# A change to a kernel

A Trainium2 kernel in raw Bass. Each change is traced through the code before it is run; then its result is given, and at the end why.

## The inputs

From the reference program:

~~~python
D_MODEL = 1024
BATCH = 1
SEQ = 256
DEPTH = 2
POOL_GROUPS = 4
POOL_GROUP_DIM = 64
POOL_WINDOWS = (2, 4, 8, 16)
POOL_DIM = POOL_GROUPS * POOL_GROUP_DIM
ATT_HEADS = 8
HEAD_DIM = 64
ATT_DIM = ATT_HEADS * HEAD_DIM
MOBA_BLOCK = 256
MOBA_TOPK = 3
MOBA_Q_CHUNK = 64
ROPE_THETA = 10000.0
SGU_GROUPS = 4
SGU_GROUP_DIM = 64
SGU_DIM = SGU_GROUPS * SGU_GROUP_DIM
SGU_CHUNK = 128
CONV_DIM = 256
CONV_WIDTH = 31
N_BRANCH = 4
FF_DIM = -(-8 * D_MODEL // (3 * 256)) * 256
IN_DIM = POOL_DIM + 3 * ATT_DIM + 2 * SGU_DIM + 2 * CONV_DIM
EPS = 1e-6
NEG = -1e30
kernel_name = 'hybrid_pool_moba_sgu_conv_gated_block'
_drawn_inputs = setup_inputs
def setup_inputs(seed: int = 0) -> dict:
    key = jax.random.key(seed)
    ks = jax.random.split(key, 32)
    L, D = DEPTH, D_MODEL
    def nrm(k, shape, scale):
        return jax.random.normal(k, shape, jnp.float32) * scale
    x = nrm(ks[0], (BATCH, SEQ, D), 1.0)
    positions = (jax.random.randint(ks[1], (BATCH, 1), 0, 1024) + jnp.arange(SEQ)[None, :]).astype(jnp.int32)
    return {
        'x': x,
        'positions': positions,
        'norm_mix_g': 1.0 + nrm(ks[2], (L, D), 0.05),
        'w_in': nrm(ks[3], (L, D, IN_DIM), D ** -0.5),
        'w_gate': nrm(ks[4], (L, D, N_BRANCH * D), D ** -0.5),
        'b_gate': nrm(ks[5], (L, N_BRANCH * D), 0.1),
        'pool_w': nrm(ks[6], (L, POOL_GROUPS, POOL_GROUP_DIM, POOL_GROUP_DIM), POOL_GROUP_DIM ** -0.5),
        'pool_scale': 1.0 + nrm(ks[7], (L, POOL_DIM), 0.1),
        'sgu_norm_g': 1.0 + nrm(ks[8], (L, SGU_DIM), 0.05),
        'sgu_norm_b': nrm(ks[9], (L, SGU_DIM), 0.02),
        'sgu_w': nrm(ks[10], (L, SGU_GROUPS, SGU_CHUNK, SGU_CHUNK), SGU_CHUNK ** -0.5),
        'sgu_b': 1.0 + nrm(ks[11], (L, SGU_GROUPS, SGU_CHUNK), 0.1),
        'conv_w': nrm(ks[12], (L, CONV_WIDTH, CONV_DIM), CONV_WIDTH ** -0.5),
        'conv_b': nrm(ks[13], (L, CONV_DIM), 0.02),
        'conv_norm_g': 1.0 + nrm(ks[14], (L, CONV_DIM), 0.05),
        'conv_norm_b': nrm(ks[15], (L, CONV_DIM), 0.02),
        'w_proj_a': nrm(ks[16], (L, POOL_DIM, D), POOL_DIM ** -0.5),
        'w_proj_b': nrm(ks[17], (L, ATT_DIM, D), ATT_DIM ** -0.5),
        'w_proj_c': nrm(ks[18], (L, SGU_DIM, D), SGU_DIM ** -0.5),
        'w_proj_d': nrm(ks[19], (L, CONV_DIM, D), CONV_DIM ** -0.5),
        'w_o': nrm(ks[20], (L, D, D), D ** -0.5),
        'norm_ffn_g': 1.0 + nrm(ks[21], (L, D), 0.05),
        'w_ffn_in': nrm(ks[22], (L, D, 2 * FF_DIM), D ** -0.5),
        'w_ffn_out': nrm(ks[23], (L, FF_DIM, D), FF_DIM ** -0.5),
        'final_norm_g': 1.0 + nrm(ks[24], (D,), 0.05),
    }
def setup_inputs(seed=0):
    import zlib
    import numpy as np
    out = dict(_drawn_inputs(seed))
    spreads = {}
    factors = {'sgu_norm_g': 3.877,
     'sgu_norm_b': 8.0,
     'conv_b': 3.351,
     'conv_norm_b': 6.914,
     'conv_norm_g': 3.013}
    for name, (base, spread) in spreads.items():
        noise = np.random.default_rng([zlib.crc32(name.encode()), seed]).standard_normal(out[name].shape)
        drawn = base * np.exp(spread * noise) if base else spread * noise
        out[name] = __import__('jax').numpy.asarray(drawn.astype(out[name].dtype))
    for name, factor in factors.items():
        out[name] = (out[name] * factor).astype(out[name].dtype)
    return out
~~~

## The kernel

This version passes the check below. Parts that the changes do not touch are left out, as marked.

~~~python
from contextlib import ExitStack
import numpy as np
import concourse.bass as bass
from concourse import mybir
ALU = mybir.AluOpType
ACT = mybir.ActivationFunctionType
AX = mybir.AxisListType
F32 = mybir.dt.float32
F32R = mybir.dt.float32r
BF16 = mybir.dt.bfloat16
I32 = mybir.dt.int32
P = 128
# ... lines 13 to 15 left out
HEAD_DIM = 64
ROPE_THETA = 10000.0
PAD = 16
RING = 3
UC = 256
W_IN_UNITS = (("q", 256), ("q", 512), ("k", 768), ("k", 1024), ("sgu_v", 2048), ("glu_gate", 2560),
# ... lines 22 to 74 left out
def build(nc, T, out, inv_freq, inv_count):
    L, D, IN_DIM = T["w_in"].shape
    S = T["x"].shape[1]
    FF = T["w_ffn_out"].shape[1]
    KT = D // P
    TT = S // P
# ... lines 81 to 84 left out
    with ExitStack() as ctx:
        def sb(name, shape, dt=F32):
            return ctx.enter_context(nc.sbuf_tensor(name, shape, dt))
        def sem(name):
            return ctx.enter_context(nc.semaphore(name))
        raw = [sb(f"raw{s}", [P, 8 * UC]) for s in range(RING)]
        w_hi = [sb(f"w_hi{s}", [P, 8 * UC], F32R) for s in range(RING)]
        w_lo = [sb(f"w_lo{s}", [P, 8 * UC], F32R) for s in range(RING)]
# ... lines 93 to 95 left out
        act_hi, act_lo = act2[:, :, 0, :], act2[:, :, 1, :]
# ... lines 97 to 131 left out
        gains = sb("gains", [P, 2 * L * KT])
# ... lines 133 to 142 left out
        ident = sb("ident", [P, P])
# ... lines 144 to 149 left out
        ifreq = sb("ifreq", [P, 1])
# ... lines 151 to 161 left out
        banks = ctx.enter_context(nc.psum_tensor("bank", [P, 8, 512], F32))
        bank = [banks[:, b, :] for b in range(8)]
        raw_full = [sem(f"raw_full{s}") for s in range(RING)]
        raw_claimed = sem("raw_claimed")
        swap_claimed = sem("swap_claimed")
        hi_ready = [sem(f"hi_ready{s}") for s in range(RING)]
        lo_ready = [sem(f"lo_ready{s}") for s in range(RING)]
        w_used = [sem(f"w_used{s}") for s in range(RING)]
# ... lines 170 to 195 left out
        act_hi_ready = sem("act_hi_ready")
        act_lo_ready = sem("act_lo_ready")
# ... lines 198 to 224 left out
        madd_done = sem("madd_done")
        ffhi_ready = sem("ffhi_ready")
        fflo_ready = sem("fflo_ready")
        mats_seen = sem("mats_seen")
        rows_in = [sem(f"rows_in{l}") for l in range(L)]
        mats_in = [sem(f"mats_in{l}") for l in range(L)]
        params_free = sem("params_free")
# ... lines 232 to 240 stand in the diff
        icnt_in = sem("icnt_in")
        gfin_in = sem("gfin_in")
        g_ready = sem("g_ready")
        pre_const = sem("pre_const")
        tail_chain = sem("tail_chain")
        ssq_ready = sem("ssq_ready")
        base_ready = sem("base_ready")
# ... lines 248 to 253 left out
        def free_at(l, b, what, after=False):
# ... lines 255 to 257 left out
        def kview(t):
            return t[:, :].rearrange("p (k n) -> p k n", n=UC)
        def wide(t):
            return t[:, :].rearrange("p (k n) -> p k n", n=D)
        def low(b):
            return bank[b][:, :].rearrange("p (f s) -> p f s", f=2)
        def conv_m(w):
            return (conv_p if w % 4 < 2 else conv_n)[:, w % 2, :]
        def across(t):
            return t[:, :].rearrange("p (k n) -> p k n", n=512)
        def quarter_of(owner, dp):
            return owner[:, dp % 2, 512 * (dp // 2):512 * (dp // 2) + 512]
        def gate_bias(branch, h):
            return bias_bufs[2][:, 512 * h:512 * h + 512] if branch == 3 else bias_bufs[h]
        def merged(dp):
            return gates[:, 2 * dp:2 * dp + 2, :].rearrange("p f s -> p (f s)")
        def main(b):
            return banks[:, b:b + 2, 0:S]
        def corr(b):
            return banks[:, b:b + 2, S:2 * S]
        x_nat = gates[:, 0:8, :].rearrange("p k s -> p (k s)").rearrange("p (t d) -> p t d", t=TT)
        g_fin = gates[:, 8:12, :].rearrange("p k s -> p (k s)")
        o_nat = gates[:, 16:24, :].rearrange("p k s -> p (k s)").rearrange("p (t d) -> p t d", t=TT)
        pos_i = gates[:, 8, :].bitcast(I32)
        posf, ang, turns = (gates[:, a:b, :] for a, b in ((9, 10), (10, 11), (11, 13)))
        junk = gates[:, 24:32, :].rearrange("p k s -> p (k s)").rearrange("p (h n) -> p h n", h=4)
        def load_x(queue, i):
            cs = slice(i * 2 * P, (i + 1) * 2 * P)
            queue.dma_start(x_nat[:, :, cs], T["x"][0].rearrange("(t p) d -> p t d", p=P)[:, :, cs])\
                .then_inc(x_in[i], 16)
        def load_quarter(queue, u, i):
            c0, ks = W_IN_UNITS[u][1], slice(2 * i, 2 * i + 2)
            queue.dma_start(kview(raw[u])[:, ks, :],
                            T["w_in"][0].rearrange("(k p) n -> p k n", p=P)[:, ks, c0:c0 + UC])\
                .then_inc(quarter_in[u][i] if i < 3 else raw_full[u], 16)
        def load_rows(queue, l):
            for name, (r0, k) in ROWS.items():
                src = T[name][l]
# ... lines 296 to 300 left out
        def load_mats(queue, l):
            queue.dma_start(ws_nat[:, :, :], T["sgu_w"][l].rearrange("g t s -> t g s")).then_inc(mats_in[l], 16)
            queue.dma_start(ln_g[:, :], T["sgu_norm_g"][l].partition_broadcast(P)).then_inc(mats_in[l], 16)
            queue.dma_start(ln_b[:, :], T["sgu_norm_b"][l].partition_broadcast(P)).then_inc(mats_in[l], 16)
            for g in range(4):
                half = slice(64 * (g % 2), 64 * (g % 2) + 64)
                queue.dma_start(sgu_bias[half, g // 2, :], T["sgu_b"][l, g].partition_broadcast(64))\
                    .then_inc(mats_in[l], 16)
                queue.dma_start(pool_w[half, g // 2, half], T["pool_w"][l, g]).then_inc(mats_in[l], 16)
# ... lines 310 to 314 left out
        def _(sp):
            def load(l, slot, use, src, n=UC):
                sp.wait_ge(lo_ready[slot], l * USES + use + 1)
                sp.sem_inc(raw_claimed, 1)
                sp.dma_start(raw[slot][:, :].rearrange("p (k n) -> p k n", n=n), src)\
                    .then_inc(raw_full[slot], 16)
            def swap(l, i):
                sp.wait_ge(bank_free[i], free_at(l, i, f"unit{i}", True))
                sp.sem_inc(swap_claimed, 1)
                src = qk[:, 2 * i:2 * i + 2, :]
                for half in range(2):
                    for head in range(2):
                        a, b = 64 * head + 32 * half, 64 * head + 32 * (1 - half)
                        sp.dma_start(swapped[a:a + 32, 2 * i:2 * i + 2, :], src[b:b + 32, :, :])\
                            .then_inc(swap_in[i], 16)
            def cols(w, l, c0):
                return w[l].rearrange("(k p) n -> p k n", p=P)[:, :, c0:c0 + UC]
            def part_k(w, l, kh, c0):
                return w[l].rearrange("(h k p) n -> h p k n", p=P, h=2)[kh, :, :, c0:c0 + 512]
            def load_bias(l, branch, h):
                if branch == 3:
                    buf, n = 2, 2 * 512
                    sp.wait_ge(s_done, (l + 1) * 2 * HP)
                else:
                    buf, n = h, 512
                    nth = GATE_BRANCH.index(branch)
                    if nth:
                        for u in (U_GATE + 4 * (nth - 1) + 2 * h, U_GATE + 4 * (nth - 1) + 2 * h + 1):
                            sp.wait_ge(bank_free[u % 4], free_at(l, u % 4, f"unit{u}", True))
                    elif h == 0:
                        sp.wait_ge(bank_free[2], free_at(l, 2, "unit6", True))
                    else:
                        sp.wait_ge(wst_done, l + 1)
                c0 = branch * D + 512 * h
                sp.dma_start(bias_bufs[buf][:, 0:n], T["b_gate"][l][c0:c0 + n].partition_broadcast(P))\
                    .then_inc(bias_in[buf], 16)
            def down(l, r0):
                return T["w_ffn_out"][l].rearrange("(j k p) n -> j p k n", p=P, k=2)[r0]
            def ffn_load(l, kind, j, slot, use):
                if kind == "G":
                    load(l, slot, use, T["w_ffn_in"][l].rearrange("(k p) (h j n) -> h j p k n", p=P, h=2, n=UC)[0, j])
                elif kind == "U":
                    load(l, slot, use, T["w_ffn_in"][l].rearrange("(k p) (h j n) -> h j p k n", p=P, h=2, n=UC)[1, j])
                else:
# ... lines 359 to 375 stand in the diff
                    if u in BIAS_LOADS:
                        load_bias(l, *BIAS_LOADS[u])
                    if u < U_GATE and W_IN_UNITS[u][0] in ("v0", "v1"):
                        load(l, slot, use, part_k(T["w_in"], l, u - 7, 1280), n=512)
                    elif u < U_GATE:
                        load(l, slot, use, cols(T["w_in"], l, W_IN_UNITS[u][1]))
                    elif gate_of(u):
                        branch, j = gate_of(u)
                        load(l, slot, use, part_k(T["w_gate"], l, j % 2, branch * D + j // 2 * 512), n=512)
                    elif u in (U_PROJ_A, U_PROJ_C, U_PROJ_D):
                        w = T["w_proj_" + {U_PROJ_A: "a", U_PROJ_C: "c", U_PROJ_D: "d"}[u]]
                        load(l, slot, use, w[l].rearrange("(k p) n -> p k n", p=P), n=D)
                    elif u < U_WO:
                        load(l, slot, use, T["w_proj_b"][l].rearrange("(j k p) n -> j p k n", p=P, k=2)[u - U_PROJ_B],
                             n=D)
                    else:
                        kh, c = divmod(u - U_WO, 2)
                        load(l, slot, use, part_k(T["w_o"], l, kh, c * 512), n=512)
                ffn_load(l, "G", 0, U_FFN % RING, U_FFN // RING)
                ffn_load(l, "U", 0, (U_FFN + 1) % RING, (U_FFN + 1) // RING)
                with sp.Fori(0, FF_ITERS) as it:
# ... lines 397 to 404 left out
            sp.wait_ge(x_ready, x_at(L, 0, -1))
            sp.dma_start(g_fin, T["final_norm_g"].partition_broadcast(P)).then_inc(gfin_in, 16)
            sp.wait_ge(out_act, 1)
            store(sp, 0)
            for t in range(TT):
                sp.wait_ge(out_dve, t + 1)
                store(sp, 2 + t)
            sp.wait_ge(out_done, 16 * 2 * TT)
        @block.gpsimd
        def _(pool):
            nc.gpsimd.memset(zeros[:, :], 0.0).then_inc(pre_const, 1)
            nc.gpsimd.memset(ident[:, :], 0.0).then_inc(pre_const, 1)
            pool.wait_ge(pre_const, 2)
            nc.gpsimd.affine_select(out=ident[:, :], in_=ident[:, :], compare_op=ALU.not_equal, fill=1.0,
                                    base=0, pattern=[[-1, P]], channel_multiplier=1).then_inc(pre_const, 1)
            nc.gpsimd.memset(ones[:, :], 1.0).then_inc(pre_const, 1)
            nc.gpsimd.memset(causal[:, :], 0.0)
            nc.gpsimd.memset(conv_h[:, :, :], 0.0)
            nc.gpsimd.memset(pool_w[:, :, :], 0.0)
            nc.gpsimd.memset(xa[:, :, 0:PAD], 0.0).then_inc(pre_const, 1)
            pool.wait_ge(pre_const, 5)
            nc.gpsimd.tensor_copy(ident16[:, :], ident[:, :])
            nc.gpsimd.affine_select(out=causal[:, :], in_=causal[:, :], compare_op=ALU.is_ge, fill=NEG,
# ... lines 428 to 434 stand in the diff
            n = [0]
            def link(l, ins):
                n[0] += 1
                ins.then_inc(pool_chain, 1)
                pool.wait_ge(pool_chain, n[0])
            def conv_taps2(l, w0, w1):
                for w in range(w0, w1):
                    pool.wait_ge(conv_mul, l * CW + w + 1)
                    tmp = conv_m(w)
                    if w == 0:
                        cb = ROWS["conv_b"][0] + 1
                        ins = nc.gpsimd.tensor_tensor(conv_a[:, 1, :], tmp, par[:, cb:cb + 1].to_broadcast([P, S]),
                                                      ALU.add)
                    else:
                        pool.wait_ge(conv_tap2, l * CW + w)
                        ins = nc.gpsimd.tensor_tensor(conv_a[:, 1, :], conv_a[:, 1, :], tmp, ALU.add)
                    ins.then_inc(conv_tap2, 1)
            for l in range(L):
# ... lines 453 to 463 left out
                link(l, nc.gpsimd.tensor_tensor(s2[:, :, 1:E], xa[:, :, 1:E], xa[:, :, 0:E - 1], ALU.add))
                link(l, nc.gpsimd.tensor_tensor(s4[:, :, 4:E], s2[:, :, 4:E], s2[:, :, 2:E - 2], ALU.add))
                link(l, nc.gpsimd.tensor_tensor(s8[:, 8:E], s4[:, 1, 8:E], s4[:, 1, 4:E - 4], ALU.add))
                link(l, nc.gpsimd.tensor_tensor(s16[:, 16:E], s8[:, 16:E], s8[:, 8:E - 8], ALU.add))
                for g, total in enumerate((s2[:, 0], s4[:, 0], s8, s16)):
                    half = slice(64 * (g % 2), 64 * (g % 2) + 64)
                    link(l, nc.gpsimd.tensor_tensor(pooled[half, g // 2, :], total[half, PAD:E],
                                                    icnt[half, g // 2, :], ALU.mult))
                nc.gpsimd.tensor_tensor(pooled[:, :, :], pooled[:, :, :], xa[:, :, PAD:E], ALU.subtract)\
                    .then_inc(pooled_ready, 1)
                conv_taps2(l, POOL_TAPS_FIRST, CW)
                for i in range(8):
                    dp = i % 4
                    b, which = (4 + dp, "C") if i < 4 else (dp, "B")
                    pool.wait_ge(bank_free[b], free_at(l, b, which, True))
                    m = gates[:, 2 * dp:2 * dp + 2, :].rearrange("p f s -> p (f s)")
                    nc.gpsimd.tensor_tensor(m, m, mtmp[:, i % 2, :], ALU.add).then_inc(madd_done, 1)
# ... lines 481 to 491 stand in the diff
                act.sem_inc(w_used[s], 1)
            for b in range(4):
                act.sem_inc(bank_free[b], 1)
            def copy(o, i):
                return nc.scalar.activation(o, i, ACT.Copy)
            def split(l, slot, use):
                act.wait_ge(raw_full[slot], (l * USES + use + 1) * 16)
                act.wait_ge(w_used[slot], l * USES + use + 1)
                copy(w_hi[slot][:, :], raw[slot][:, :]).then_inc(hi_ready[slot], 1)
            def xg_hi(l, n, i):
                act.wait_ge(x_ready, x_at(l, n, i))
                for f in range(2):
                    k = 2 * i + f
                    last = nc.scalar.activation(act_hi[:, k, :], x_res[:, k, :], ACT.Copy,
                                                scale=gains[:, l * KT + n * L * KT + k:l * KT + n * L * KT + k + 1])
                last.then_inc(act_hi_ready, 1)
# ... lines 508 to 511 left out
            def rms_copy(l, n):
                b, what = (6, "R1") if n == 0 else (7, "R2")
                act.wait_ge(rms_done, l * 2 + (n + 1))
                copy(rms_b[:, 0, :], bank[b][:, 0:S]).then_inc(bank_free[b], 1)
            def unit_done(l, u):
                act.wait_ge(w_used[u % RING], l * USES + (u // RING + 2))
            def evac(l, u):
                b = u % 4
                if u < 4:
                    unit_done(l, u)
                    copy(qk[:, 2 * u:2 * u + 2, :], low(b)).then_inc(bank_free[b], 1)
                elif u == 4:
                    unit_done(l, u)
                    act.wait_ge(diag_ready, l * 2 + 1)
                    for t in range(TT):
                        last = nc.scalar.activation(zv[:, t, :], low(b)[:, t, :], ACT.Gelu_apprx_tanh,
                                                    scale=rms_t[:, t:t + 1])
# ... lines 529 to 534 left out
                elif u == 5:
                    act.wait_ge(bank_free[b], free_at(l, b, "unit5", True))
                    nc.scalar.activation(glu_t[:, :, :], glu_t[:, :, :], ACT.Tanh, scale=0.5).then_inc(glu_ready, 1)
# ... lines 538 to 547 left out
                elif u in (U_GATE_D + 2, U_WO):
                    for i in (0, 1) if u < U_WO else (2, 3):
                        act.wait_ge(mt_done, l * 4 + i + 1)
                        copy(y_hi[:, 2 * i:2 * i + 2, :], low(4 + i)).then_inc(act_hi_ready, 1)
# ... lines 552 to 566 left out
            def misc(l, u):
# ... lines 568 to 584 left out
                if u == 7:
                    act.wait_ge(wst_done, l + 1)
                    copy(wsT[:, :, :], bank[6][:, :].rearrange("p (g s) -> p g s", g=4)).then_inc(bank_free[6], 1)
# ... lines 588 to 596 left out
                if u - 1 in ATT:
                    hp = ATT.index(u - 1)
                    act.wait_ge(rden_ready, l * HP + hp + 1)
                    for i in range(2):
                        for q, (a, b) in enumerate(((0, P), (P, 3 * P))):
                            c = 2 * q + i
                            last = nc.scalar.activation(probs[:, i, a:b], probs[:, i, a:b], ACT.Copy,
                                                        scale=rden[:, c:c + 1])
                    last.then_inc(probs_ready, 1)
                if u - 2 in ATT:
                    hp = ATT.index(u - 2)
                    for i in range(2):
                        act.wait_ge(pt_done, l * 2 * HP + 2 * hp + i + 1)
                        copy(probsT[:, i, :], bank[6 + i][:, 0:3 * P]).then_inc(bank_free[6 + i], 1)
                if u - 3 in ATT:
                    hp = ATT.index(u - 3)
                    act.wait_ge(pv_done, l * HP + hp + 1)
                    copy(y_hi[:, 2 + hp, :], bank[6][:, 0:S]).then_inc(yhi_ready, 1)
                if u == 14:
                    act.wait_ge(yc_ready, l + 1)
                    copy(y_hi[:, 6:8, :], yc_f).then_inc(yhi_ready, 1)
                if u == 16:
                    act.wait_ge(pool_done, l + 1)
                    for f in range(2):
                        c = ROWS["pool_scale"][0] + f
                        last = nc.scalar.activation(ya_f[:, f, :], bank[7][:, f * S:(f + 1) * S], ACT.Copy,
                                                    scale=par[:, c:c + 1])
                    last.then_inc(bank_free[7], 1)
                    act.wait_ge(bank_free[7], free_at(l, 7, "pool", True))
                    copy(y_hi[:, 0:2, :], ya_f).then_inc(yhi_ready, 1)
                if u == 22:
                    act.wait_ge(ct2_done, l + 1)
                    for f in range(2):
                        last = nc.scalar.activation(yd_f[:, f, :], bank[5][:, f * S:(f + 1) * S], ACT.Identity,
                                                    scale=half_cn[:, f:f + 1], bias=half_cn[:, 2 + f:3 + f])
# ... lines 632 to 634 left out
                if u == 24:
                    act.wait_ge(yd_ready, l + 1)
                    copy(y_hi[:, 8:10, :], yd_f[:, :, :]).then_inc(yhi_ready, 1)
                if u in ACT_TAPS:
                    w0 = sum(ACT_TAPS[v] for v in ACT_TAPS if v < u)
                    for w in range(w0, w0 + ACT_TAPS[u]):
# ... lines 641 to 646 left out
                        nc.scalar.activation(conv_m(w), src, ACT.Copy, scale=par[:, c:c + 1])\
                            .then_inc(conv_mul, 1)
            def ffn_corr(l, slot, use, j, up, first=False):
# ... lines 650 to 653 left out
                copy(o[:, 0, :], c[:, 0, :])
                act.wait_ge(w_used[slot], l * USES + (use + 2))
                copy(o[:, 1, :], c[:, 1, :]).then_inc(corr_copied, 1)
# ... lines 657 to 659 left out
            def ffn_hi(l, even, j):
                act.wait_ge(ffa_ready, l * FF_STEPS + (j + 1))
                copy(ff_hi[:, 0 if even else 1, :, :], ff_a).then_inc(ffhi_ready, 1)
            def quarter(u, i):
                act.wait_ge(quarter_in[u][i] if i < 3 else raw_full[u], 16)
                act.wait_ge(w_used[u], 1)
                copy(kview(w_hi[u])[:, 2 * i:2 * i + 2, :], kview(raw[u])[:, 2 * i:2 * i + 2, :])\
                    .then_inc(quarter_hi[u] if i < 3 else hi_ready[u], 1)
            def first_x(i):
                act.wait_ge(xt_done, i + 1)
# ... lines 670 to 676 stand in the diff
            act.wait_ge(gains_ready, 1)
            first_x(0)
            first_x(1)
            quarter(0, 1)
            for i in (2, 3):
                quarter(0, i)
# ... lines 683 to 689 stand in the diff
                for i in range(4):
                    act.wait_ge(act_lo_ready, i + 1)
                    nc.scalar.activation(sq[:, 2 * i:2 * i + 2, :], low(4 + i), ACT.Square).then_inc(sq_done, 1)
                keep_x(3)
            first_norm()
            for l in range(L):
                if l > 0:
                    split(l, 0, 0)
# ... lines 698 to 700 left out
                    split(l, 1, 0)
# ... lines 702 to 705 left out
                    split(l, 2, 0)
                for u in range(U_FFN):
# ... lines 708 to 710 left out
                    if not urgent:
                        split(l, (u + 3) % RING, (u + 3) // RING)
                    evac(l, u)
                    misc(l, u)
                    if urgent:
                        split(l, (u + 3) % RING, (u + 3) // RING)
                ffn_corr(l, U_FFN % RING, U_FFN // RING, 0, False, True)
                split(l, (U_FFN + 3) % RING, (U_FFN + 3) // RING)
# ... lines 719 to 738 left out
            def last_square(n):
# ... lines 740 to 742 left out
                else:
                    act.wait_ge(w_used[(UNITS - 1) % RING], L * USES + 1)
                nc.scalar.activation(junk[:, dp, :], bank[4 + dp][:, :], ACT.Square, accum_out=ssq[:, dp:dp + 1])\
                    .then_inc(ssq_ready, 1)
            def root(t):
                act.wait_ge(ssq_ready, 2 * t + 2)
                act.wait_ge(base_ready, t + 1)
                nc.scalar.activation(st[:, 4 + t:5 + t], ssq[:, 2 + t:3 + t], ACT.Sqrt, scale=1.0 / D,
                                     bias=st[:, t:t + 1]).then_inc(root_ready, 1)
            def scaled_half(t):
# ... lines 753 to 755 left out
                nc.scalar.activation(o, o, ACT.Copy, scale=st[:, 2 + t:3 + t]).then_inc(out_act, 1)
# ... lines 757 to 767 left out
        def _(pe):
# ... lines 769 to 772 left out
            def weights(l, slot, use):
                pe.wait_ge(lo_ready[slot], l * USES + use + 2)
            def bank_wait(l, b, what):
                pe.wait_ge(bank_free[b], free_at(l, b, what))
            def unit(l, slot, b, a_hi=act_hi, a_lo=act_lo):
                hi, lo = kview(w_hi[slot]), kview(w_lo[slot])
                for f in range(2):
                    fs = slice(f * P, f * P + P)
                    for k in range(KT):
# ... lines 782 to 799 stand in the diff
                for t in range(TT):
                    ts = slice(t * P, t * P + P)
                    for k in range(KT):
                        o = low(b)[:, t, :]
                        nc.tensor.matmul(o, act_hi[:, k, ts], hi[:, k, :], start=(k == 0), stop=False)
                        nc.tensor.matmul(o, act_hi[:, k, ts], lo[:, k, :], start=False, stop=False)
                        last = nc.tensor.matmul(o, act_lo[:, k, ts], hi[:, k, :], start=False, stop=(k == KT - 1))
                last.then_inc(w_used[slot], 1)
            def unit_tokens(slot, half, out_banks, tile=None):
                hi, lo = across(w_hi[slot]), across(w_lo[slot])
                for t in range(TT):
                    ts, o = slice(t * P, t * P + P), bank[out_banks[t]][:, :]
                    for k in range(4):
                        kk = 4 * half + k
                        nc.tensor.matmul(o, act_hi[:, kk, ts], hi[:, k, :], start=(kk == 0), stop=False)
                        nc.tensor.matmul(o, act_hi[:, kk, ts], lo[:, k, :], start=False, stop=False)
                        last = nc.tensor.matmul(o, act_lo[:, kk, ts], hi[:, k, :], start=False, stop=(kk == KT - 1))
                    if tile is not None and half == 1 and t == 0:
                        last.then_inc(tile, 1)
                last.then_inc(w_used[slot], 1)
            def unit_wo(slot, kh, c):
                hi, lo = across(w_hi[slot]), across(w_lo[slot])
                for f in range(4):
                    fs = slice(f * P, f * P + P)
                    for k in range(4):
                        kk = 4 * kh + k
                        last = mm3(low(2 * c + f // 2)[:, f % 2, :], hi[:, k, fs], lo[:, k, fs], y_hi[:, kk, :],
# ... lines 827 to 829 left out
                last.then_inc(w_used[slot], 1)
            def proj_rows(slot, b0, in_hi, in_lo, first, last_k, done=None, order=range(4), free=None):
                hi, lo = wide(w_hi[slot]), wide(w_lo[slot])
# ... lines 833 to 845 left out
                last.then_inc(w_used[slot], 1)
            def merged_turn(l, h):
                pe.wait_ge(merged_ready, l * 4 + 2 * h + 2)
                for j in range(2):
                    b = 4 + 2 * h + j
                    bank_wait(l, b, "T")
# ... lines 852 to 857 left out
            def ffn_half(slot, b, f, ks):
                hi, lo, fs = kview(w_hi[slot]), kview(w_lo[slot]), slice(f * P, f * P + P)
# ... lines 860 to 865 left out
            def unit_rows(slot, e, last_k, done=None):
                hi, lo = wide(w_hi[slot]), wide(w_lo[slot])
# ... lines 868 to 875 left out
                last.then_inc(w_used[slot], 1)
# ... lines 877 to 891 left out
            def misc(l, u):
# ... lines 893 to 938 left out
                if u == 13:
# ... lines 940 to 942 left out
                    for g in range(4):
                        for t in range(TT):
                            c0 = (g // 2) * S + t * P
# ... lines 946 to 948 left out
                if u - 3 in ATT:
                    hp = ATT.index(u - 3)
                    for i in range(2):
                        pe.wait_ge(bank_free[6 + i], free_at(l, 6 + i, f"PT{hp}", True))
                        o = bank[6][64 * i:64 * i + 64, :]
                        c0 = (2 * hp + i) * HEAD_DIM
# ... lines 955 to 966 left out
                if u == 21:
# ... lines 968 to 970 left out
                    for t in range(TT):
                        for f in range(2):
                            last = nc.tensor.transpose(bank[5][:, t * 256 + f * P:t * 256 + (f + 1) * P],
                                                       conv_a[:, f, t * P:(t + 1) * P], ident[:, :])
                    last.then_inc(ct1_done, 1)
                if u == 22:
                    bank_wait(l, 5, "cT2")
                    pe.wait_ge(bank_free[5], free_at(l, 5, "cT1", True))
                    for t in range(TT):
                        for f in range(2):
                            last = nc.tensor.transpose(bank[5][:, f * S + t * P:f * S + (t + 1) * P],
                                                       conv_n[:, t, f * P:(f + 1) * P], ident[:, :])
                    last.then_inc(ct2_done, 1)
            def ffn_in(l, slot, use, b, j):
# ... lines 985 to 987 left out
                ffn_half(slot, b, 1, range(KT)).then_inc(w_used[slot], 1)
# ... lines 989 to 999 left out
                                        U_PROJ_B + 1: ("B", 4, 0, 2), U_PROJ_D: ("D", 8, 4, 3)}[u]
                pe.wait_ge(ylo_ready, l * 3 + ready)
                first, complete = u != U_PROJ_B + 1, u != U_PROJ_B
                proj_rows(u % RING, b0, y_hi[:, k0:k0 + 2, :], y_lo[:, k0:k0 + 2, :], first, complete, done=pj_done if complete and which != "D" else None,
                          order=ORDER_A if which == "A" else range(4), free=(l, which) if first else None)
            def warm(n):
                for _ in range(n):
                    nc.tensor.matmul(bank[3][:, 0:P], zeros[:, :], zeros[:, :], start=True, stop=True)
            def first_x(i):
                pe.wait_ge(x_in[i], 16)
                for f in range(2):
                    for t in range(TT):
                        k = 2 * i + f
                        last = nc.tensor.transpose(low(4 + i)[:, f, t * P:(t + 1) * P], x_nat[:, t, k * P:(k + 1) * P],
                                                   ident[:, :])
                last.then_inc(xt_done, 1)
            def quarter(u, i):
                if i < 3:
# ... lines 1018 to 1031 stand in the diff
            pe.wait_ge(gains_ready, 1)
# ... lines 1033 to 1039 stand in the diff
            for l in range(L):
                for u in range(U_WO):
                    if l == 0 and u < 2:
                        if u == 1:
                            for i in range(4):
                                last = quarter(1, i)
                            last.then_inc(w_used[1], 1)
# ... lines 1047 to 1049 left out
                    if u == 7:
                        for t in range(TT):
                            bank_wait(l, V_BANK[t], f"unit{7 + t}")
                    elif gate_of(u):
                        branch, h, nth, bt = pair_of(u)
                        if gate_of(u)[1] % 2 == 0:
                            for t in range(TT):
# ... lines 1057 to 1061 left out
                    elif u < N_IN and W_IN_UNITS[u][0] in ("v0", "v1"):
# ... lines 1063 to 1065 left out
                    elif u < N_IN and W_IN_UNITS[u][0] == "sgu_v":
# ... lines 1067 to 1074 left out
                for j in range(4):
                    u, (kh, c) = U_WO + j, divmod(j, 2)
                    weights(l, u % RING, u // RING)
                    pe.wait_ge(act_lo_ready, l * 12 + (4 + 2 * kh + 2))
# ... lines 1079 to 1087 left out
                for i in range(2):
                    pe.wait_ge(act_lo_ready, l * 12 + (8 + i + 1))
# ... lines 1090 to 1096 left out
                pe.wait_ge(act_lo_ready, l * 12 + (8 + 2 + 1))
# ... lines 1098 to 1100 left out
                pe.wait_ge(act_lo_ready, l * 12 + (8 + 3 + 1))
                ffn_half(g, 0, 0, (6, 7)).then_inc(half_done, 1)
                ffn_half(g, 0, 1, (6, 7)).then_inc(w_used[g], 1)
# ... lines 1104 to 1107 left out
                ffn_half(up, 2, 1, (6, 7)).then_inc(w_used[up], 1)
# ... lines 1109 to 1111 left out
                for dp in range(4) if l < L - 1 else TURN_ORDER:
                    b = 4 + dp
                    pe.wait_ge(bank_free[b], free_at(l, b, {4: "stat2", 7: "R2"}.get(b, "T"), True))
# ... lines 1115 to 1134 left out
        def _(dve):
            dve.sem_inc(lo_ready[0], 1)
# ... lines 1137 to 1160 left out
            def split(l, slot, use):
                dve.wait_ge(hi_ready[slot], l * USES + use + 1)
                V.tensor_tensor(w_lo[slot][:, :], raw[slot][:, :], w_hi[slot][:, :].bitcast(F32), ALU.subtract)\
                    .then_inc(lo_ready[slot], 1)
            def x_update(l, n, i):
                xv = x_res[:, 2 * i:2 * i + 2, :]
                if n == 0:
                    V.tensor_tensor(xv, low(4 + i), xv, ALU.add).then_inc(x_ready, 1)
                else:
                    V.scalar_tensor_tensor(xv, low(i), 0.5, xv, ALU.mult, ALU.add).then_inc(x_ready, 1)
            def y_wait(l, i):
                if i < 3:
                    dve.wait_ge(ydp_done, (l - 1) * 3 + (i + 1))
                else:
                    dve.wait_ge(w_used[(UNITS - 1) % RING], l * USES + 1)
            def xg_lo(l, n, i):
                dve.wait_ge(act_hi_ready, l * 12 + (8 * n + i + 1))
# ... lines 1178 to 1182 left out
                last.then_inc(act_lo_ready, 1)
            def square_sum(l, n, i):
                dve.wait_ge(sq_done, l * 8 + (4 * n + i + 1))
                link(l, V.tensor_tensor(sq[:, 0:2, :], sq[:, 0:2, :], sq[:, 2 * i:2 * i + 2, :], ALU.add))
                if i == 3:
                    V.tensor_tensor(sq[:, 0, :], sq[:, 0, :], sq[:, 1, :], ALU.add).then_inc(ssum_ready, 1)
            def norm_scale(l, n):
                b, what = (7, "stat1") if n == 0 else (4, "stat2")
                dve.wait_ge(stat_done, l * 2 + (n + 1))
                V.tensor_scalar(st[:, 0:2], bank[b][:, 0:2], 1.0 / D, EPS, ALU.mult, ALU.add).then_inc(bank_free[b], 1)
# ... lines 1193 to 1199 left out
            def unit_done(l, u):
                dve.wait_ge(w_used[u % RING], l * USES + (u // RING + 2))
# ... lines 1202 to 1204 left out
            def conv_taps(l, w0, w1):
                for w in range(w0, w1):
# ... lines 1207 to 1212 left out
                    else:
                        dve.wait_ge(conv_tap, l * CW + w)
                        ins = V.scalar_tensor_tensor(conv_a[:, 0, :], src, par[:, c:c + 1], conv_a[:, 0, :],
                                                     ALU.mult, ALU.add)
                    ins.then_inc(conv_tap, 1)
            def misc(l, u):
                rope = 4 if l == 0 else 3
                if rope <= u < rope + 4:
# ... lines 1221 to 1230 left out
                    V.tensor_tensor(dst, dst, r, ALU.add).then_inc(rope_ready, 1)
# ... lines 1232 to 1251 left out
                if u == 8:
# ... lines 1253 to 1265 left out
                    V.tensor_tensor(zv[:, :, :], zv[:, :, :],
                                    ln_b[:, :].unsqueeze(1).to_broadcast([P, TT, 256]), ALU.add).then_inc(vn_ready, 1)
# ... lines 1268 to 1391 left out
            def merge_d(l, i):
# ... lines 1393 to 1396 left out
                V.tensor_tensor(m, m, g, ALU.add).then_inc(merged_ready, 1)
            def merged_lo(l, i):
                dve.wait_ge(act_hi_ready, l * 12 + (4 + i + 1))
                V.tensor_tensor(y_lo[:, 2 * i:2 * i + 2, :], low(4 + i), y_hi[:, 2 * i:2 * i + 2, :].bitcast(F32),
                                ALU.subtract).then_inc(act_lo_ready, 1)
                dve.wait_ge(act_lo_ready, l * 12 + (4 + i + 1))
                dve.sem_inc(bank_free[4 + i], 1)
            def ffn_gate(l, slot, use, j, first=False):
                dve.wait_ge(w_used[slot], l * USES + (use + 2))
                dve.wait_ge(corr_copied, l * 2 * FF_STEPS + (2 * j + 1))
                V.tensor_tensor(ff_g, ff_g, main(0), ALU.add).then_inc(bank_free[0], 1)
# ... lines 1408 to 1411 left out
            def ffn_up(l, slot, use, j, first=False):
                dve.wait_ge(silu_done, l * FF_STEPS + (j + 1))
                V.tensor_tensor(ff_g, ff_g, rms_b[:, :, :].to_broadcast([P, 2, S]), ALU.mult).then_inc(ffs_ready, 1)
                dve.wait_ge(w_used[slot], l * USES + (use + 2))
                dve.wait_ge(corr_copied, l * 2 * FF_STEPS + (2 * j + 2))
                V.tensor_tensor(ff_u, ff_u, main(2), ALU.add).then_inc(bank_free[2], 1)
# ... lines 1418 to 1422 left out
            def ffn_lo(l, even, j):
                e = 0 if even else 1
                dve.wait_ge(ffhi_ready, l * FF_STEPS + (j + 1))
                V.tensor_tensor(ff_lo[:, e, :, :], ff_a, ff_hi[:, e, :, :].bitcast(F32), ALU.subtract)\
                    .then_inc(fflo_ready, 1)
            dve.wait_ge(pre_pe, 1)
            V.tensor_copy(gains[:, 0:L * KT], bank[0][:, 0:L * KT]).then_inc(gains_ready, 1)
            dve.wait_ge(gains_ready, 1)
            def quarter(u, i):
                if i < 3:
                    dve.wait_ge(quarter_hi[u], i + 1)
                else:
                    dve.wait_ge(hi_ready[u], 1)
                ks = slice(2 * i, 2 * i + 2)
                V.tensor_tensor(kview(w_lo[u])[:, ks, :], kview(raw[u])[:, ks, :], kview(w_hi[u])[:, ks, :].bitcast(F32),
                                ALU.subtract).then_inc(quarter_lo[u] if i < 3 else lo_ready[u], 1)
            magic = 1.5 * 2.0 ** 23
            turn = [0]
            def chain(ins):
                turn[0] += 1
# ... lines 1443 to 1454 stand in the diff
            quarter(0, 1)
            for i in (2, 3):
                quarter(0, i)
# ... lines 1458 to 1472 stand in the diff
                c3 = float(np.float32(2 * np.pi - c1 - c2))
                rest = ang.to_broadcast([P, 2, S])
                for c in (c1, c2, c3):
                    chain(V.scalar_tensor_tensor(angles[:, :, :], turns, -c, rest, ALU.mult, ALU.add))
                    rest = angles[:, :, :]
# ... lines 1478 to 1484 stand in the diff
                if l > 0:
                    split(l, 0, 0)
                    for i in range(4):
                        y_wait(l, i)
                        x_update(l, 0, i)
                        if i >= 1:
                            xg_lo(l, 0, i - 1)
                    xg_lo(l, 0, 3)
                    split(l, 1, 0)
                    for i in range(1, 4):
                        square_sum(l, 0, i)
                    split(l, 2, 0)
                for u in range(U_FFN):
# ... lines 1498 to 1503 left out
                    if u != U_WO + 2:
                        split(l, (u + 3) % RING, (u + 3) // RING)
                norm_scale(l, 1)
                ffn_gate(l, U_FFN % RING, U_FFN // RING, 0, True)
                split(l, (U_FFN + 3) % RING, (U_FFN + 3) // RING)
                ffn_up(l, (U_FFN + 1) % RING, (U_FFN + 1) // RING, 0, True)
                ffn_lo(l, True, 0)
                def ffn_unit(l, base_u, use0, it, c):
                    ahead = c + 2
                    split(l, (base_u + ahead) % RING, use0 + ((base_u + ahead) // RING - base_u // RING))
# ... lines 1514 to 1535 left out
            def base(t):
                V.tensor_scalar(st[:, t:t + 1], ssq[:, t:t + 1], 1.0 / D, EPS, ALU.mult, ALU.add).then_inc(base_ready, 1)
# ... lines 1538 to 1562 left out
def kernel(**inputs):
# ... lines 1564 to 1568 left out
    arrays, T = {}, {}
    for name in _INS:
        a = _np.ascontiguousarray(inputs[name])
        arrays[f"in_{name}"] = a
        T[name] = nc.dram_tensor(f"in_{name}", a.shape, _mybir.dt.from_np(a.dtype), kind="ExternalInput").ap()
    S = inputs["x"].shape[1]
# ... lines 1575 to 1589 left out
~~~

## The check

Each version is built for the chip and then run in the instruction-level simulator with its race detector on. The run must end, and the outputs must be finite and agree with the reference within bounds. A version can fail by a data race, a semaphore race, a deadlock, NaN or inf, wrong values, a read of memory that it has not written, or a refusal by the build. The simulator fills memory that was never written with NaN and refuses most reads of bytes that still belong to an earlier tile.

## Change 1, to the kernel above

~~~diff
--- before.py
+++ after.py
@@ -232,9 +232,13 @@
         dve_chain = sem("dve_chain")
         pool_chain = sem("pool_chain")
         x_in = [sem(f"x_in{i}") for i in range(4)]
+        half_in = sem("half_in")
+        half_hi = sem("half_hi")
         gain_in = sem("gain_in")
         ffn_gain_in = sem("ffn_gain_in")
         gains_ready = sem("gains_ready")
+        first_hi = sem("first_hi")
+        first_lo = sem("first_lo")
         pos_in = sem("pos_in")
         ifreq_in = sem("ifreq_in")
         turns_chain = sem("turns_chain")
@@ -359,17 +363,21 @@
                     load(l, slot, use, down(l, j), n=D)
             load_quarter(sp, 0, 0)
             load_x(sp, 1)
-            load_quarter(sp, 0, 2)
+            load_quarter(sp, 0, 1)
             load_x(sp, 3)
             load_quarter(sp, 0, 3)
             for i in range(4):
                 load_quarter(sp, 1, i)
+            c0, w_rows = W_IN_UNITS[2][1], T["w_in"][0].rearrange("(k p) n -> p k n", p=P)
+            for h, landed in enumerate((half_in, raw_full[2])):
+                ks = slice(4 * h, 4 * h + 4)
+                sp.dma_start(kview(raw[2])[:, ks, :], w_rows[:, ks, c0:c0 + UC]).then_inc(landed, 16)
             sp.dma_start(pos_i, T["positions"].to_broadcast([P, S])).then_inc(pos_in, 16)
             sp.dma_start(ifreq[:, :], inv_freq).then_inc(ifreq_in, 16)
             for l in range(L):
                 for u in range(U_FFN):
                     slot, use = u % RING, u // RING
-                    if l == 0 and u < 2:
+                    if l == 0 and u < 3:
                         continue
                     if 6 <= u <= 9:
                         swap(l, u - 6)
@@ -428,7 +436,9 @@
                                     base=0, pattern=[[-1, P]], channel_multiplier=1).then_inc(pre_const, 1)
             pool.sem_inc(madd_done, 1)
             pool.wait_ge(params_free, 1)
+            pool.wait_ge(raw_full[2], 16)
             load_rows(pool, 0)
+            pool.wait_ge(raw_full[0], 16 * 2)
             pool.dma_start(icnt[:, :, :], inv_count).then_inc(icnt_in, 16)
             pool.dma_start(gain_rows[FFN_GAINS:FFN_GAINS + L * KT, :], T["norm_ffn_g"].rearrange("l (r p) -> (l r) p", p=P))\
                 .then_inc(ffn_gain_in, 16)
@@ -481,11 +491,11 @@
             assert n[0] == L * POOL_CHAIN_PER_LAYER
         @block.scalar
         def _(act):
-            load_x(act, 0)
             act.dma_start(gain_rows[0:L * KT, :], T["norm_mix_g"].rearrange("l (r p) -> (l r) p", p=P))\
                 .then_inc(gain_in, 16)
+            load_x(act, 0)
             load_x(act, 2)
-            load_quarter(act, 0, 1)
+            load_quarter(act, 0, 2)
             for s in (1, 2):
                 act.sem_inc(lo_ready[s], 1)
             for s in range(RING):
@@ -670,7 +680,16 @@
                 for f in range(2):
                     k = 2 * i + f
                     last = nc.scalar.activation(act_hi[:, k, :], low(4 + i)[:, f, :], ACT.Copy, scale=gains[:, k:k + 1])
+                    if k == 0:
+                        last.then_inc(first_hi, 1)
                 last.then_inc(act_hi_ready, 1)
+            def unit2_halves():
+                hi = kview(w_hi[2])
+                act.wait_ge(half_in, 16)
+                act.wait_ge(w_used[2], 1)
+                copy(hi[:, 0:4, :], kview(raw[2])[:, 0:4, :]).then_inc(half_hi, 1)
+                act.wait_ge(raw_full[2], 16)
+                copy(hi[:, 4:8, :], kview(raw[2])[:, 4:8, :]).then_inc(hi_ready[2], 1)
             act.wait_ge(pre_const, 4)
             copy(junk[:, 0, 0:1], ones[:, 0:1])
             quarter(0, 0)
@@ -683,7 +702,7 @@
                 first_x(i)
             for i in range(4):
                 quarter(1, i)
-            split(0, 2, 0)
+            unit2_halves()
             def keep_x(i):
                 copy(x_res[:, 2 * i:2 * i + 2, :], low(4 + i)).then_inc(bank_free[4 + i], 1)
             def first_norm():
@@ -782,18 +801,18 @@
                         last = mm3(low(b)[:, f, :], hi[:, k, fs], lo[:, k, fs], a_hi[:, k, :], a_lo[:, k, :],
                                    k == 0, k == KT - 1)
                 last.then_inc(w_used[slot], 1)
-            def unit_pair(slot, b, i, a_hi=act_hi, a_lo=act_lo):
+            def unit_pair(slot, b, ks, a_hi=act_hi, a_lo=act_lo):
                 hi, lo = kview(w_hi[slot]), kview(w_lo[slot])
                 for f in range(2):
                     fs = slice(f * P, f * P + P)
-                    for k in (2 * i, 2 * i + 1):
+                    for k in ks:
                         last = mm3(low(b)[:, f, :], hi[:, k, fs], lo[:, k, fs], a_hi[:, k, :], a_lo[:, k, :],
                                    k == 0 and f == 0, k == KT - 1, skip=True)
                 return last
             def unit_early(slot, b, ready):
                 for i in range(KT // 2):
                     pe.wait_ge(act_lo_ready, ready + (i + 1))
-                    last = unit_pair(slot, b, i)
+                    last = unit_pair(slot, b, (2 * i, 2 * i + 1))
                 last.then_inc(w_used[slot], 1)
             def unit_natural(slot, b):
                 hi, lo = kview(w_hi[slot]), kview(w_lo[slot])
@@ -1018,14 +1037,19 @@
                     pe.wait_ge(quarter_lo[u], i + 1)
                 else:
                     weights(0, u, 0)
-                return unit_pair(u, u, i)
+                if (u, i) == (0, 0):
+                    pe.wait_ge(first_lo, 1)
+                    unit_pair(0, 0, (0,))
+                    pe.wait_ge(act_lo_ready, 1)
+                    return unit_pair(0, 0, (1,))
+                return unit_pair(u, u, (2 * i, 2 * i + 1))
             pe.wait_ge(pre_const, 1)
             warm(34)
             pe.wait_ge(pre_const, 3)
-            first_x(0)
             pe.wait_ge(gain_in, 16)
             nc.tensor.transpose(bank[0][:, 0:L * KT], gain_rows[0:L * KT, :], ident[0:L * KT, 0:L * KT])\
                 .then_inc(pre_pe, 1)
+            first_x(0)
             first_x(1)
             first_x(2)
             warm(12)
@@ -1033,7 +1057,8 @@
             for i in range(4):
                 if i == 1:
                     first_x(3)
-                pe.wait_ge(act_lo_ready, i + 1)
+                if i > 0:
+                    pe.wait_ge(act_lo_ready, i + 1)
                 last = quarter(0, i)
             last.then_inc(w_used[0], 1)
             pe.wait_ge(pre_const, 6)
@@ -1443,12 +1468,24 @@
                 ins.then_inc(turns_chain, 1)
                 dve.wait_ge(turns_chain, turn[0])
             def first_x(i):
-                dve.wait_ge(act_hi_ready, i + 1)
                 for f in range(2):
                     k = 2 * i + f
+                    if k == 0:
+                        dve.wait_ge(first_hi, 1)
+                    else:
+                        dve.wait_ge(act_hi_ready, i + 1)
                     last = V.scalar_tensor_tensor(act_lo[:, k, :], low(4 + i)[:, f, :], gains[:, k:k + 1],
                                                   act_hi[:, k, :].bitcast(F32), ALU.mult, ALU.subtract)
+                    if k == 0:
+                        last.then_inc(first_lo, 1)
                 last.then_inc(act_lo_ready, 1)
+            def unit2_halves():
+                hi, lo, whole = kview(w_hi[2]), kview(w_lo[2]), kview(raw[2])
+                dve.wait_ge(half_hi, 1)
+                V.tensor_tensor(lo[:, 0:4, :], whole[:, 0:4, :], hi[:, 0:4, :].bitcast(F32), ALU.subtract)
+                dve.wait_ge(hi_ready[2], 1)
+                V.tensor_tensor(lo[:, 4:8, :], whole[:, 4:8, :], hi[:, 4:8, :].bitcast(F32), ALU.subtract)\
+                    .then_inc(lo_ready[2], 1)
             quarter(0, 0)
             first_x(0)
             first_x(1)
@@ -1458,15 +1495,6 @@
                 first_x(i)
             for i in range(4):
                 quarter(1, i)
-            dve.wait_ge(pos_in, 16)
-            chain(V.tensor_copy(posf[:, 0, :], pos_i))
-            dve.wait_ge(ifreq_in, 16)
-            chain(V.tensor_scalar(ang[:, 0, :], posf[:, 0, :], ifreq[:, 0:1], None, ALU.mult))
-            V.tensor_scalar(turns[:, 0, :], ang[:, 0, :], 1.0 / (2 * np.pi), None, ALU.mult)
-            chain(V.tensor_scalar(turns[:, 1, :], ang[:, 0, :], 1.0 / (2 * np.pi), 0.25, ALU.mult, ALU.add))
-            chain(V.tensor_scalar(turns, turns, magic, None, ALU.add))
-            chain(V.tensor_scalar(turns, turns, magic, None, ALU.subtract))
-            dve.wait_ge(pre_const, 6)
             def reduce_angles():
                 c1 = 6.28125
                 c2 = float(np.float32(np.round((2 * np.pi - c1) * 2 ** 20) / 2 ** 20))
@@ -1478,7 +1506,16 @@
                 chain(V.tensor_scalar(angles[:, 0, :], angles[:, 0, :], 3.1415925, -3.1415925, ALU.min, ALU.max))
                 chain(V.tensor_scalar(angles[:, 1, :], angles[:, 1, :], 0.5 * np.pi, 3.1415925, ALU.add, ALU.min))
                 V.tensor_scalar(angles[:, 1, :], angles[:, 1, :], -3.1415925, None, ALU.max).then_inc(angles_ready, 1)
-            split(0, 2, 0)
+            unit2_halves()
+            dve.wait_ge(pos_in, 16)
+            chain(V.tensor_copy(posf[:, 0, :], pos_i))
+            dve.wait_ge(ifreq_in, 16)
+            chain(V.tensor_scalar(ang[:, 0, :], posf[:, 0, :], ifreq[:, 0:1], None, ALU.mult))
+            V.tensor_scalar(turns[:, 0, :], ang[:, 0, :], 1.0 / (2 * np.pi), None, ALU.mult)
+            chain(V.tensor_scalar(turns[:, 1, :], ang[:, 0, :], 1.0 / (2 * np.pi), 0.25, ALU.mult, ALU.add))
+            chain(V.tensor_scalar(turns, turns, magic, None, ALU.add))
+            chain(V.tensor_scalar(turns, turns, magic, None, ALU.subtract))
+            dve.wait_ge(pre_const, 6)
             for i in range(1, 4):
                 square_sum(0, 0, i)
             for l in range(L):
~~~

### Trace

1. Hunks in order.
- Semaphores: `half_in`, `half_hi`, `first_hi` and `first_lo` are added.
- SP queue: unit 0's quarter 1 replaces quarter 2. Unit 2 goes into `raw[2]` as two k-halves, on `half_in` and `raw_full[2]`. The loop skips `u < 3`.
- Pool: waits on `raw_full[2]` >= 16 and `raw_full[0]` >= 32 are added around `load_rows`.
- ACT queue: the gain rows go before `load_x(act, 0)`, and quarter 2 replaces quarter 1.
- ACT compute: `first_x` increments `first_hi` after k = 0, and `unit2_halves` replaces `split(0, 2, 0)`.
- PE: `unit_pair` takes `ks`, quarter (0,0) is split by k, and the gain transpose moves before `first_x(0)`.
- DVE: `first_x` waits on `first_hi` for k = 0 and increments `first_lo`. `unit2_halves` is added, and the angle block moves after it.

2. Unit 0's quarters. `load_quarter` increments `quarter_in[u][i] if i < 3 else raw_full[u]`. Quarters 1 and 2 swap queues but keep their own semaphores and k slices: SP has 0, 1, 3 and ACT has 2. The waiter names the semaphore rather than the queue, so arrival order does not matter. This closes.

3. Unit 2's load. h = 0 writes k 0..3 and adds 16 to `half_in`. h = 1 writes k 4..7 and adds 16 to `raw_full[2]`. Can ACT read the first half before it lands? `act.wait_ge(half_in, 16)` precedes the copy of `[:, 0:4, :]`, and `act.wait_ge(raw_full[2], 16)` precedes the copy of `[:, 4:8, :]`. Each DMA has a whole 16 on its own semaphore, as the Trainium skill's DMA page requires for "all data landed". ACT does not rely on a wait on `raw_full[2]` for half 0.

4. The counts for slot 2. `hi_ready[2]` gets one increment, as `split` gave. `lo_ready[2]` gets one from ACT at the start and one from DVE's second subtraction, making 2. PE's `weights(0, 2, 0)` asks 0 + 0 + 2 = 2. Unit 5's load has use 1 and asks 2. `raw_full[2]` then stands at 16, and unit 5 brings it to 32 = (0 + 1 + 1) * 16, which its split expects. DVE reads half 0 after `half_hi` and half 1 after `hi_ready[2]`. The first subtraction has no increment, but VectorE is strict FIFO and the second one, which starts after it, carries `lo_ready[2]`. The skipped `load` also drops one `raw_claimed` increment; no printed line waits on `raw_claimed`, and any waiter would be in lines left out.

5. Does Pool deadlock? `raw_full[0]` gets 16 from quarter 3 of unit 0 and 16 from unit 3, slot 0, use 1. Unit 3's `load` waits `lo_ready[0]` >= 2: DVE's initial 1 plus `quarter(0, 3)`. That path needs ACT, the gains, the x loads and `pre_const` 4, and Pool's increments to `pre_const` come before its new waits. SP now meets u = 3 first in its loop. No cycle appears in printed lines. The parameter rows and `icnt` only arrive later. Unit 6 cannot make the `raw_full[0]` wait ambiguous, since the threshold is 32 and the count never falls.

6. PE prologue. The gain transpose writes bank 0 after `gain_in` and `pre_const` 3, and `first_x` writes banks 4 to 7, so the swap meets no shared bank. `gains_ready` is still waited on before quarter (0,0) overwrites bank 0, so DVE's copy of the gains has ended by then.

7. PE accumulation in quarter (0,0). `unit_pair(0, 0, (0,))` runs f = 0, k = 0 with start true, which clears bank 0's bits. It then runs f = 1, k = 0 with start false onto clear bits, which overwrites. `unit_pair(0, 0, (1,))` accumulates both. This follows the PSUM page's rule of one `first_mm` for two groups with disjoint columns. The k = 0 operands are covered: `first_lo` follows `first_hi` in DVE, and `quarter_lo[0]` >= 1 covers the weights. `act_lo_ready` >= 1 precedes k = 1. For i = 1..3 the outer wait remains. The arithmetic is sound.

8. ACT against DVE in `first_x(0)`. ACT, after `xt_done` >= 1:
- f = 0: reads `low(4)[:, 0, :]`, writes `act_hi[:, 0, :]`, increments `first_hi`.
- f = 1: reads `low(4)[:, 1, :]`, writes `act_hi[:, 1, :]`, increments `act_hi_ready`.

DVE, now:
- f = 0: waits `first_hi` >= 1, then reads `low(4 + i)[:, f, :]`, which is `low(4)[:, 0, :]`.
- f = 1: waits `act_hi_ready` >= 1.

`low(b)` rearranges one bank, `bank[b]`, as "p (f s) -> p f s" with f = 2. Both f halves are therefore the same 2 KiB bank 4, columns 0..255 and 256..511, on all 128 partitions.

9. Is ACT's f = 1 read of bank 4 ordered with DVE's f = 0 read of bank 4? ACT waits for nothing between its two activations. DVE's f = 0 needs only `first_hi`, raised when ACT's f = 0 completes, which is when ACT's f = 1 runs. The removed `dve.wait_ge(act_hi_ready, i + 1)` ahead of both f was the line that ordered the pair. No other printed wait replaces it: `gains_ready` and DVE's `quarter(0, 0)` come earlier and say nothing of ACT's f = 1.

10. Does reading disjoint columns excuse it? The Trainium skill's PSUM page says that two engines on the same bank × quadrant collide even for a ScalarE read against a VectorE read, and for disjoint columns. Such reads raise `PSUM_COLLISION` and mostly return wrong data. The bytes in SBUF are ordered; the bank is not. In `first_norm`, ACT waits `act_lo_ready, i + 1` before the `Square` of `low(4 + i)`, although that Square needs no output of DVE. That fits keeping the two engines off one bank. For i = 1..3 the branch still waits `act_hi_ready`, so only bank 4 at i = 0 is exposed.

11. The DVE angle block. It moves whole, with its `pos_in`, `ifreq_in` and `pre_const` 6 waits and the same `chain` order, so `turns_chain` counts are unchanged. It writes `gates` rows 9..12, apart from x in rows 0..7. `reduce_angles` is only defined between and is used later. This closes.

12. Weighing. Counts, operands and accumulation hold. One access pair lost its order: ACT's k = 1 read and DVE's k = 0 read of PSUM bank 4, very early in the run. The forecast is a PSUM bank conflict reported as a data race. The doubt left is whether the detector treats two reads of one bank as a conflict; if it does not, the printed lines show no other fault.

Verdict before the run: it fails with a data race (chance of passing: 37 in 100).

### Result

The version failed with a data race.

~~~text
PsumBankConflict: PSUM bank conflict (core 0): DVE READ(bank) and the earlier Activation READ(bank) both use PSUM bank 4, partitions 0-31, and nothing orders them: the earlier instruction is Activation instruction #8 and engine DVE is only synchronized with Activation instructions through #7.
Prior Instruction I-889 : ACT Activation out=[dt.float32r@act2_set+512:[[4096, 128], [1, 256]]] in=[dt.float32@bank_set+2304:[[4096, 128], [1, 256]], 0, dt.float32@gains_set+1:[[32, 128], [1, 1]], 0] func=ActivationFunctionType.Copy  update:S[act_hi_ready]++1
Current Instruction I-6089 : DVE TensorScalarPtr wait:S[first_hi]>=1 out=[dt.float32r@act2_set+256:[[4096, 128], [1, 256]]] in=[dt.float32@bank_set+2048:[[4096, 128], [1, 256]], dt.float32@gains_set:[[32, 128], [1, 1]], dt.float32@act2_set:[[4096, 128], [1, 256]]] op0=AluOpType.mult reverse0=False op1=AluOpType.subtract reverse1=False apply_transpose=False is_tensor_scalar_addr=False is_scalar_tensor_tensor=True is_tensor_tensor_scan=False negate_second_output=False  update:S[first_lo]++1
~~~

## Trying a fix

Step 9 found it. I-889 is ACT's k = 1 read of bank 4, Activation #8; I-6089 is DVE's k = 0 read, synchronized only through #7 by `first_hi`. ACT must wait for `first_lo` before k = 1, which keeps the early k = 0 path.

~~~diff
--- before.py
+++ after.py
@@ -683,4 +683,5 @@
                     if k == 0:
                         last.then_inc(first_hi, 1)
+                        act.wait_ge(first_lo, 1)
                 last.then_inc(act_hi_ready, 1)
             def unit2_halves():
~~~

The bank 4 reads now alternate: ACT k = 0, DVE k = 0, ACT k = 1, DVE k = 1. No cycle arises, because DVE's k = 0 needs only `first_hi`, `gains_ready` and its own `quarter(0, 0)`, and ACT supplies its part earlier. `first_lo` has one increment and every wait asks 1. The main doubt is a fault hidden so far, such as a left-out waiter on `raw_claimed`, whose total is one lower. That weighs lightly. Chance of passing: 83 in 100.

The patched version passed the check.

The pass confirms that ACT's wait on `first_lo` orders the bank 4 reads and closes no cycle in the simulator; the patched version was not run on a chip. The patch cures the fault and keeps the early k = 0 start. It gives up ACT's k = 1 beside DVE's k = 0, an overlap that one bank does not allow. The doubt over `raw_claimed` rested on left-out lines, and the run met no hang there.

## Why change 1 failed

The rule, from the Trainium skill's PSUM page: two engines on one bank × quadrant at the same time collide, reads against reads and disjoint columns included. Before the change, `dve.wait_ge(act_hi_ready, i + 1)` ahead of both k kept DVE off the bank until ACT had read both halves. A chip would be harmed if the two reads overlap: by that page, error 1004 and mostly wrong data.

The trace in hindsight. The forecast was right. Steps 8 to 10 decided it, and step 10's exposure, "only bank 4 at i = 0", matches the message. The result settles step 12's doubt: the checker does count two reads of one bank. Step 4 left `raw_claimed` to left-out lines, and step 5's "No cycle appears in printed lines" likewise covers only what is printed; the patched version keeps those waits, so its pass speaks for them in the simulator. Step 5's conclusion about unit 6 holds, but its reason is too weak: a count that never falls can still be filled early by a later DMA. What keeps Pool's wait for 32 exact is that unit 6's `load` waits `lo_ready[0]` >= 3, which follows the splits of unit 3, and ACT's split waits for `raw_full[0]` >= 32. Step 12 saw no other fault, and the pass agrees.

To carry over. When a wait on a whole PSUM bank is split so that a second engine may start after the first half, check whether the first engine still has an access to the same bank × quadrant to come that nothing orders with the second engine's, reads and disjoint columns included.
